# State-space mixer, then gated causal attention, with residuals and RMS normalization

A Trainium2 kernel in Tile, and a series of changes to it. Each change is traced through the code, then its result is given.

The kernel streams weight tiles from DRAM on `SP`, splits each into a high and a low F32R part with `ACT` and `DVE`, and multiplies them on `PE` into five main PSUM banks, unit by unit in the order of `units`. The smaller work (convolution, decay matrices, norms, rotary embedding, attention) is written as generators in `Side`, which `some` advances between matmuls according to a modelled clock and `force` advances without regard to it. The dictionary `st` carries the flags by which one generator or block waits for another while the program is being written out. Tiles of the tags in `Slots` are taken and given back by hand, and three PSUM banks of tag `s` serve the side work. Semaphores follow from the order in which accesses to a tile are written, so a read sees the writes that stand before it in that order.

## The inputs

The reference program's inputs, by name, type and shape:

~~~text
x: float32 [1, 256, 2048]
a_norm_g: float32 [1, 2048]
a_w_in: float32 [1, 2048, 10304]
a_conv_w: float32 [1, 4, 6144]
a_conv_b: float32 [1, 6144]
a_dt_bias: float32 [1, 64]
a_A_log: float32 [1, 64]
a_D: float32 [1, 64]
a_gnorm_g: float32 [1, 4096]
a_w_out: float32 [1, 4096, 2048]
kv_norm_g: float32 [2048]
w_kv: float32 [2048, 4096]
b_norm_g: float32 [1, 2048]
b_w_in: float32 [1, 2048, 4096]
b_w_out: float32 [1, 2048, 2048]
final_norm_g: float32 [2048]
~~~

## The kernel

This version passes the check below.

~~~python
import math
from contextlib import ExitStack
import concourse.bass as bass
import concourse.tile as tile
from concourse import mybir
from concourse._compat import with_exitstack
from concourse.masks import make_identity
F32 = mybir.dt.float32
F32R = mybir.dt.float32r
I32 = mybir.dt.int32
AF = mybir.ActivationFunctionType
OP = mybir.AluOpType
P = 128
L = 256
D = 2048
DI = 4096
CONV = 6144
NIN = 10304
G = 8
NH = 16
NEG = -1.0e30
EPS = 1e-5
RAW_BUFS = 3
HI_BUFS = 5
LOOK = 3
MAIN_BANKS = 5
LAG = 1500.0
LAG_END = -500.0
CATCH_UP = 0.5
MARGIN = 300.0
ORDER = "B0 d0 C0 x0 z0 x1 z1 x2 z2 x3 z3 B1 C1 x4 o0 z4 o1 x5 o2 z5 o3 x6 o10 z6 o11 x7 o12 z7 o13 p0 p1 p2 p3".split()
COPY = 3000.0
CROSS = 180.0
class Slots:
    def __init__(self, pool, sizes, banks=None):
        self.pool, self.banks, self.held = pool, banks, {}
        self.shape = {t: shape for t, (shape, _) in sizes.items()}
        self.idle = {t: list(range(n)) for t, (_, n) in sizes.items()}
    def free(self, tag):
        return len(self.idle[tag])
    def take(self, tag):
        assert self.idle[tag], tag
        i = self.idle[tag].pop(0)
        t = self.pool.tile(self.shape[tag], F32, name=tag, tag=f"{tag}{i}", bufs=1)
        self.held[t.tensor.name] = tag, i
        if self.banks is not None:
            self.banks.add(t.tensor.name)
        return t
    def give(self, name):
        tag, i = self.held.pop(name)
        self.idle[tag].append(i)
class Clock:
    def __init__(self):
        self.writes, self.reads, self.last, self.banks = {}, {}, 0.0, set()
    def part(self, a):
        if a.tensor.name in self.banks:
            return a.tensor.name, 0, 0
        row = a.ap[0][0]
        first = a.offset % row if row else a.offset
        return a.tensor.name, first, first + sum(step * (n - 1) for step, n in a.ap[1:])
    def after(self, log, part, engine):
        name, lo, hi = part
        return max([end + (engine.latency if by is engine else CROSS) for x, y, end, by in log.get(name, ())
                    if x <= hi and y >= lo], default=0.0)
    def put(self, log, part, end, engine):
        name, lo, hi = part
        log[name] = [e for e in log.get(name, ()) if e[0] < lo or e[1] > hi][-7:] + [(lo, hi, end, engine)]
class Paced:
    def __init__(self, clock, engine, cost, latency):
        self.clock, self.engine, self.cost, self.latency, self.ns = clock, engine, cost, latency, 0.0
    def __getattr__(self, name):
        call = getattr(self.engine, name)
        def run(out, *args, **kw):
            c = self.clock
            ins = [c.part(a) for a in (*args, *kw.values()) if isinstance(a, bass.AP)]
            to = c.part(out)
            start = max([self.ns, c.after(c.writes, to, self), c.after(c.reads, to, self)]
                        + [c.after(c.writes, i, self) for i in ins])
            self.ns = c.last = start + self.cost(name, out, args, kw)
            c.put(c.writes, to, self.ns, self)
            for i in ins:
                c.put(c.reads, i, self.ns, self)
            return call(out, *args, **kw)
        return run
class Side:
    def __init__(self, engines, lag):
        self.gens, self.engines, self.lag = [], engines, lag
    def add(self, gen, ready=None):
        self.gens.append([gen, ready, 0.0])
    def advance(self, entry):
        gen, ready, _ = entry
        if ready is not None and not ready():
            return 0
        before = [e.ns for e in self.engines]
        at = 0.0
        try:
            entry[1] = next(gen)
            if isinstance(entry[1], float):
                at, entry[1] = entry[1], None
        except StopIteration:
            self.gens.remove(entry)
        entry[2] = max([e.ns for e, b in zip(self.engines, before) if e.ns > b], default=at)
        return 1
    def some(self, most):
        PE = self.engines[0]
        for entry in list(self.gens):
            if most <= 0 or any(e.ns > PE.ns + self.lag() for e in self.engines):
                return
            if entry[2] <= PE.ns - MARGIN:
                most -= self.advance(entry)
    def step(self):
        return sum([self.advance(entry) for entry in list(self.gens)])
@with_exitstack
def trunk_kernel(ctx: ExitStack, tc: tile.TileContext, x, a_norm_g, a_w_in, a_conv_w, a_conv_b,
                 a_dt_bias, a_A_log, a_D, a_gnorm_g, a_w_out, kv_norm_g, w_kv, b_norm_g, b_w_in,
                 b_w_out, final_norm_g, rope_cs, out):
    nc = tc.nc
    clock = Clock()
    def is_ap(v):
        return isinstance(v, bass.AP)
    def pe_cost(name, out, args, kw):
        n = math.prod(out.shape[1:])
        if name == "transpose":
            return n / 1.2
        if kw["rhs"].dtype == F32R:
            return n / 2.4 + 2.0
        return 4 * n / 2.4 * (0.56 if out.shape[0] == 64 else 1.02)
    def act_cost(name, out, args, kw):
        fixed = 50.0 if args[0].tensor.name in clock.banks else 93.0
        return math.prod(out.shape[1:]) / 1.2 + fixed + 94.0 * sum(
            is_ap(kw.get(k)) for k in ("scale", "bias", "accum_out"))
    def dve_cost(name, out, args, kw):
        n = max(math.prod(a.shape[1:]) for a in (out, *filter(is_ap, args)))
        scalars = {"tensor_scalar": args[1:3], "scalar_tensor_tensor": args[1:2]}.get(name, ())
        return n / 0.96 + 69.0 + 60.0 * sum(map(is_ap, scalars))
    PE = Paced(clock, nc.tensor, pe_cost, 0.0)
    ACT = Paced(clock, nc.scalar, act_cost, 143.0)
    DVE = Paced(clock, nc.vector, dve_cost, 127.0)
    POOL, SP = nc.gpsimd, nc.sync
    def dram(t, offset, ap):
        return bass.AP(tensor=t.tensor, offset=t.offset + offset, ap=ap)
    const = ctx.enter_context(tc.tile_pool(name="const", bufs=1))
    big = ctx.enter_context(tc.tile_pool(name="big", bufs=1))
    wts = ctx.enter_context(tc.tile_pool(name="wts", bufs=RAW_BUFS))
    hbm = ctx.enter_context(tc.tile_pool(name="hbm", bufs=1, space=bass.MemoryType.DRAM))
    psum = ctx.enter_context(tc.tile_pool(name="psum", bufs=1, space=bass.MemoryType.PSUM))
    scratch = ExitStack()
    work = scratch.enter_context(tc.tile_pool(name="ssd", bufs=2, reuse_waits="tile"))
    S = [Slots(work, {"half": ([P, L], 2), "u": ([P, 4, L], 2), "xs": ([P, 4, L], 3), "xd": ([P, 2, 512], 1),
                      "cb": ([P, 384], 4), "em": ([P, 2, 384], 2), "z": ([P, 4, L], 1), "yt": ([P, 4, L], 2)})]
    banks = Slots(psum, {"s": ([P, 512], 8 - MAIN_BANKS)}, clock.banks)
    ctx.enter_context(tc.manual_schedule())
    left = [0.0]
    side = Side([PE, ACT, DVE], lambda: min(LAG, LAG_END + CATCH_UP * (left[0] - PE.ns)))
    def of(tag):
        return banks if tag in banks.shape else S[0]
    def can(*tags):
        return lambda: all(of(t).free(t) > 0 for t in tags)
    def take(tag):
        return of(tag).take(tag)
    freed = []
    def give(*tiles):
        for t in tiles:
            name = t.tensor.name
            freed.append((banks if name in banks.held else S[0], name, clock.last))
    def settle(until):
        for f in [f for f in freed if f[2] <= until]:
            f[0].give(f[1])
            freed.remove(f)
    def force(until):
        settle(math.inf)
        while not until():
            assert side.step(), "side work waits for itself"
            settle(math.inf)
    def some(most):
        settle(PE.ns - MARGIN)
        side.some(most)
    def copied(t):
        copies[0] = max(PE.ns, copies[0]) + 1000.0
        clock.put(clock.writes, clock.part(t), copies[0] + COPY, POOL)
        return copies[0] + COPY
    def make_room(tag):
        force(can(tag))
    blocks = []
    def block(w, ncols, col, ks, operand, form, evac, key, begin=None):
        blocks.append(dict(w=w, ncols=ncols, col=col, ks=ks, operand=operand, form=form, evac=evac, key=key,
                           begin=begin))
    units = []
    def lay_out():
        for b in blocks:
            ks = b["ks"][::8 if b["form"] == "dt" else 2]
            if b["form"] == "rows":
                units.extend([(b, k, None) for k in ks[:3]] + [(b, k, j) for j in (0, 1) for k in ks[3:]])
            else:
                units.extend((b, k, None) for k in ks)
        def late(first, n, m):
            i = next(i for i, u in enumerate(units) if u[0] is first)
            p, q = units[i:i + n], units[i + n:i + 2 * n]
            units[i:i + 2 * n] = p[:n - m] + q[:n - m] + p[n - m:] + q[n - m:]
        late(blocks[n_out], 8, 2)
        late(blocks[n_fin], 8, 2)
    RAW, HI, LO = {}, {}, {}
    loads, copies, ended = [0.0], [0.0], {}
    def load(u):
        if u >= len(units) or units[u][2] == 1:
            return
        b, k, _ = units[u]
        if b["form"] == "dt":
            if k:
                RAW[u] = RAW[u - 1]
                return
            t = wts.tile([P, 16, 64], F32, name="raw_dt", tag="raw")
            src = dram(b["w"], b["col"], [[b["ncols"], P], [P * b["ncols"], 16], [1, 64]])
        else:
            t = wts.tile([P, 2, 512], F32, name="raw", tag="raw")
            src = dram(b["w"], k * P * b["ncols"] + b["col"], [[b["ncols"], P], [P * b["ncols"], 2], [1, 512]])
        SP.dma_start(t, src)
        RAW[u] = t
        loads[0] = max(loads[0], ACT.ns, DVE.ns) + 1400.0
        clock.put(clock.writes, clock.part(t), loads[0] + 2000.0, SP)
    def split(u):
        b, k, j = units[u]
        if j == 1:
            HI[u], LO[u] = HI.pop(("kept", k)), LO.pop(("kept", k))
            return lambda: None
        t = RAW.pop(u)
        shape = [P, 8, 128] if b["form"] == "dt" else [P, 2, 512]
        hi = wts.tile(shape, F32R, name="hi", tag="hi", bufs=HI_BUFS)
        lo = wts.tile(shape, F32R, name="lo", tag="lo", bufs=HI_BUFS)
        HI[u], LO[u] = hi, lo
        if j == 0:
            HI["kept", k], LO["kept", k] = hi, lo
        if b["form"] == "dt":
            t = t[:, k:k + 8, None, :].to_broadcast([P, 8, 2, 64])
            hi, lo = (v.rearrange("p k (c j) -> p k c j", c=2) for v in (hi, lo))
        ACT.ns = max(ACT.ns, ended.get(u - HI_BUFS, 0.0))
        ACT.activation(hi, t, AF.Copy)
        return lambda: DVE.tensor_sub(lo, t, hi.bitcast(F32))
    accs = {}
    def bank(name):
        t = psum.tile([P, 512], F32, name=name, tag="mm", bufs=MAIN_BANKS)
        clock.banks.add(t.tensor.name)
        return t
    def products(u):
        b, k, row = units[u]
        acc = accs.setdefault(id(b), {})
        hi, lo, k0, k1 = HI.pop(u), LO.pop(u), b["ks"][0], b["ks"][-1]
        last = k + (7 if b["form"] == "dt" else 1) == k1
        if b["form"] == "dt":
            if k == 0:
                acc[0] = bank("ps_dt")
            for i in range(8):
                xo = b["operand"](k + i)
                PE.matmul(acc[0], lhsT=hi[:, i, :], rhs=xo, start=k + i == 0, stop=False)
                PE.matmul(acc[0][:, :L], lhsT=lo[:, i, :], rhs=xo[:, :L], start=False, stop=k + i == 15)
            if last:
                b["evac"](acc[0], 0)
            some(4)
            return
        rows = (0, 1) if row is None else (row,)
        for j in range(4) if b["form"] == "w" else rows:
            if k == k0:
                acc[j] = bank("ps")
            for i in range(2):
                xo = b["operand"](k + i)
                first, end = k + i == k0, k + i == k1
                if b["form"] == "w":
                    PE.matmul(acc[j], lhsT=hi[:, i, j * P:(j + 1) * P], rhs=xo, start=first, stop=False)
                    PE.matmul(acc[j][:, :L], lhsT=lo[:, i, j * P:(j + 1) * P], rhs=xo[:, :L], start=False, stop=end)
                else:
                    xh, xl = xo[:, j * P:(j + 1) * P], xo[:, L + j * P:L + (j + 1) * P]
                    PE.matmul(acc[j], lhsT=xh, rhs=hi[:, i, :], start=first, stop=False)
                    PE.matmul(acc[j], lhsT=xh, rhs=lo[:, i, :], start=False, stop=False)
                    PE.matmul(acc[j], lhsT=xl, rhs=hi[:, i, :], start=False, stop=end)
                    if not end:
                        some(2)
            if last:
                b["evac"](acc[j], j)
            if u < 8 and j % 2 == 0:
                next(prep, None)
            some(2)
    def halves(ps, scale=1.0):
        t = take("half")
        ACT.activation(t, ps[:, L:2 * L], AF.Copy, scale=scale)
        S[0].give(t.tensor.name)
        return ps[:, :L], t
    ga = const.tile([16, P], F32, name="ga")
    SP.dma_start(ga, dram(a_norm_g, 0, [[P, 16], [1, P]]))
    xl = [big.tile([P, D], F32, name=f"xl{t}", tag=f"y{4 + t}") for t in range(2)]
    xv = x[0].rearrange("(t p) d -> p t d", p=P)
    for h in range(4):
        for t in range(2):
            SP.dma_start(xl[t][:, h * 512:(h + 1) * 512], xv[:, t, h * 512:(h + 1) * 512])
    ident = const.tile([P, P], F32, name="ident")
    make_identity(nc, ident)
    vec = const.tile([112, P], F32, name="vec")
    row = 0
    for src, n in ((a_conv_b, 48), (a_gnorm_g, 32), (kv_norm_g, 16), (b_norm_g, 16)):
        POOL.dma_start(vec[row:row + n, :], dram(src, 0, [[P, n], [1, P]]))
        row += n
    em = take("em")
    cwr = em[:, 0, :256].rearrange("p (a b) -> p a b", a=2)[:96]
    POOL.dma_start(cwr, dram(a_conv_w, 0, [[P, 96], [96 * P, 2], [1, P]]))
    dta = const.tile([P, 2], F32, name="dta")
    for h in range(2):
        POOL.dma_start(dta[h * 64:(h + 1) * 64, 0:1], dram(a_dt_bias, 0, [[1, 64], [1, 1]]))
        POOL.dma_start(dta[h * 64:(h + 1) * 64, 1:2], dram(a_A_log, 0, [[1, 64], [1, 1]]))
    dr = const.tile([32, 2], F32, name="dr")
    POOL.dma_start(dr, dram(a_D, 0, [[2, 32], [1, 2]]))
    tri = const.tile([P, 384], F32, name="tri", tag="c0")
    POOL.memset(tri, 1.0)
    for c in (0, 256):
        POOL.affine_select(out=tri[:, c:c + P], in_=tri[:, c:c + P], compare_op=OP.is_ge, fill=0.0, base=0,
                           pattern=[[1, P]], channel_multiplier=-1)
    def rsqrt(t, count):
        v, h, y, a = (t[:, i, :] for i in range(4))
        DVE.tensor_scalar(v, v, 1.0 / count, EPS, op0=OP.mult, op1=OP.add)
        if DVE.ns > PE.ns:
            yield
        DVE.tensor_scalar(y.bitcast(I32), v.bitcast(I32), 1, None, op0=OP.logical_shift_right)
        DVE.tensor_scalar(h, v, -0.5, None, op0=OP.mult)
        if DVE.ns > PE.ns:
            yield
        DVE.tensor_scalar(y.bitcast(I32), y.bitcast(I32), -1, 0x5F3759DF, op0=OP.mult, op1=OP.add)
        if DVE.ns > PE.ns:
            yield
        for _ in range(3):
            DVE.tensor_mul(a, y, y)
            if DVE.ns > PE.ns:
                yield
            DVE.tensor_mul(a, a, h)
            if DVE.ns > PE.ns:
                yield
            DVE.scalar_tensor_tensor(y, a, 1.5, y, op0=OP.add, op1=OP.mult)
            if DVE.ns > PE.ns:
                yield
    def at_once(gen):
        for _ in gen:
            pass
    g_a = const.tile([P, 16], F32, name="g_a")
    pa = take("s")
    PE.transpose(pa[:, :16], ga, ident[:16, :16])
    ACT.activation(g_a, pa[:, :16], AF.Copy)
    banks.give(pa.tensor.name)
    ss = const.tile([P, 2, 4], F32, name="ss")
    early = big.tile([P, 2, 1024], F32, name="early", tag="y6")
    for h in range(4):
        ACT.activation(early[:, 0, :512], xl[0][:, h * 512:(h + 1) * 512], AF.Square, accum_out=ss[:, 0, h:h + 1])
        v = xl[1][:, h * 512:(h + 1) * 512]
        DVE.scalar_tensor_tensor(early[:, 1, :512], v, 1.0, v, op0=OP.mult, op1=OP.mult, accum_out=ss[:, 1, h:h + 1])
    nt = const.tile([P, 4, 2], F32, name="nt0")
    DVE.tensor_reduce(nt[:, 0, :], ss, axis=mybir.AxisListType.X, op=OP.add)
    at_once(rsqrt(nt, D))
    r0 = nt[:, 2, :]
    gv = const.tile([P, 112], F32, name="gv")
    cbias = const.tile([P, 48], F32, name="cbias")
    g_gn, g_kv, g_b = gv[:, 48:80], gv[:, 80:96], gv[:, 96:112]
    dw = const.tile([32, 2, 64], F32, name="dw")
    Dv = const.tile([P, 32], F32, name="Dv")
    cw = const.tile([P, 192], F32, name="cw")
    negA = const.tile([P, 1], F32, name="negA")
    def parameters():
        p = take("s")
        PE.transpose(p[:, 0:32], dw.rearrange("p a b -> p (a b)"), ident[:32, :32])
        PE.transpose(p[:, 128:224], cwr[:, 0, :], ident[:96, :96])
        PE.transpose(p[:, 224:320], cwr[:, 1, :], ident[:96, :96])
        PE.transpose(p[:, 320:432], vec, ident[:112, :112])
        ACT.activation(Dv, p[:, 0:32], AF.Copy)
        ACT.activation(cw, p[:, 128:320], AF.Copy, scale=0.5)
        ACT.activation(gv, p[:, 320:432], AF.Copy)
        give(p, em)
        DVE.tensor_scalar(cbias, gv[:, 0:48], 0.5, None, op0=OP.mult)
        ACT.activation(negA, dta[:, 1:2], AF.Exp)
        DVE.tensor_scalar(negA, negA, -1.0, None, op0=OP.mult)
    def operand(dst, v, gain):
        ACT.activation(dst[:, :L], v, AF.Copy, scale=gain)
        DVE.scalar_tensor_tensor(dst[:, L:], v, gain, dst[:, :L].bitcast(F32), op0=OP.mult, op1=OP.subtract)
    def operands(dst, v):
        ACT.activation(dst[:, :, :L], v, AF.Copy)
        DVE.tensor_sub(dst[:, :, L:], v, dst[:, :, :L].bitcast(F32))
    hT = big.tile([P, 16, 2 * L], F32R, name="hT", tag="op")
    yn = {}
    st = {}
    def h_gen():
        for k in range(16):
            if k % 4 == 0:
                c = slice(k * P, (k + 4) * P)
                DVE.tensor_scalar(xl[0][:, c], xl[0][:, c], r0[:, 0:1], None, op0=OP.mult)
                ACT.activation(xl[1][:, c], xl[1][:, c], AF.Copy, scale=r0[:, 1:2])
            p = take("s")[:, :L]
            for t in range(2):
                PE.transpose(p[:, t * P:(t + 1) * P], xl[t][:, k * P:(k + 1) * P], ident)
            operand(hT[:, k, :], p, g_a[:, k:k + 1])
            st["h", k] = True
            banks.give(p.tensor.name)
            yield
    def dt_evac(ps, j):
        a, t = halves(ps)
        w = big.tile([P, 5, L], F32, name="dtw", tag="y7")
        DVE.scalar_tensor_tensor(w[:, 0, :], a, dta[:, 0:1], t, op0=OP.add, op1=OP.add)
        side.add(dt_gen(w))
    def dt_gen(w):
        u, m, e, s, s2 = (w[:, i, :] for i in range(5))
        DVE.scalar_tensor_tensor(m, u, -1.0, u, op0=OP.mult, op1=OP.min)
        yield
        ACT.activation(e, m, AF.Exp)
        yield
        DVE.tensor_scalar(m, e, 2.0, None, op0=OP.add)
        DVE.reciprocal(s2, m)
        DVE.tensor_mul(s, e, s2)
        yield
        DVE.tensor_mul(s2, s, s)
        DVE.tensor_scalar(m, s2, 1.0 / 17, None, op0=OP.mult)
        for n in range(7, 0, -1):
            DVE.scalar_tensor_tensor(m, m, 1.0 / (2 * n + 1), s2, op0=OP.add, op1=OP.mult)
            if n % 2:
                yield
        DVE.scalar_tensor_tensor(m, m, 1.0, s, op0=OP.add, op1=OP.mult)
        DVE.tensor_scalar(e, u, 0.0, None, op0=OP.max)
        dt = s2
        DVE.scalar_tensor_tensor(dt, m, 2.0, e, op0=OP.mult, op1=OP.add)
        yield
        a, b = m, e
        DVE.tensor_scalar(a, dt, negA, None, op0=OP.mult)
        n = 1
        while n < L:
            DVE.tensor_add(b[:, n:], a[:, n:], a[:, :L - n])
            DVE.tensor_copy(b[:, :n], a[:, :n])
            a, b = b, a
            n *= 2
            if n in (4, 16, 64):
                yield
        yield
        AC = hbm.tile([64, L], F32, name="AC")
        POOL.dma_start(AC, a[64:128, :])
        st["AC"] = AC
        DVE.tensor_copy(b[64:128, :], a[64:128, :])
        DVE.tensor_copy(b[0:64, :], dt[0:64, :])
        yield can("s")
        p = take("s")[:, :L].rearrange("p (t c) -> p t c", t=2)
        for t in range(2):
            PE.transpose(p[:, t, :], b[:, t * P:(t + 1) * P], ident)
        yield
        dal = const.tile([P, 2, P], F32, name="dal", tag="c2")
        ACT.activation(dal, p, AF.Copy)
        give(p)
        st["dal"] = dal
    def conv_gen(u, c, key, group=None):
        v = take("xs")
        for j in range(4):
            k = 3 * 48 + c + j
            ACT.activation(v[:, j, :], u[:, j, :], AF.Identity, bias=cbias[:, c + j:c + j + 1], scale=cw[:, k:k + 1])
        for i in (1, 2, 3):
            yield
            for j in range(4):
                k = (3 - i) * 48 + c + j
                DVE.scalar_tensor_tensor(v[:, j, i:], u[:, j, :L - i], cw[:, k:k + 1], v[:, j, i:],
                                         op0=OP.mult, op1=OP.add)
        yield
        ACT.activation(u, v, AF.Tanh)
        yield
        DVE.scalar_tensor_tensor(v, u, 1.0, v, op0=OP.add, op1=OP.mult)
        give(u)
        st[key] = v
        if group is None:
            return
        yield lambda: "dal" in st and can("xd")()
        xd = take("xd")
        for i in (0, 2):
            yield can("s")
            p = take("s").rearrange("p (t c) -> p t c", t=2)
            for e in range(2):
                for t in range(2):
                    PE.transpose(p[:, t, e * P:(e + 1) * P], v[:, i + e, t * P:(t + 1) * P], ident)
            yield
            h = 2 * (c + i)
            DVE.tensor_mul(xd[:, :, i * P:(i + 2) * P].rearrange("p t (h c) -> p t h c", h=4),
                           p.rearrange("p t (h c) -> p t h c", h=4),
                           st["dal"][:, :, h:h + 4, None].to_broadcast([P, 2, 4, 64]))
            give(p)
        st["xd", group] = xd
    def conv_evac(c, key, group=None):
        def evac(ps, j):
            if j == 0:
                make_room("u")
                st["u"] = take("u")
            u = st["u"]
            a, t = halves(ps)
            DVE.tensor_add(u[:, j, :], a, t)
            if j == 3:
                side.add(conv_gen(u, c, key, group), can("xs"))
        return evac
    def cb_gen(q):
        B, C = st.pop(("B", q)), st.pop(("C", q))
        for j in range(4):
            yield can("s", "cb")
            p, cb = take("s")[:, :384], take("cb")
            PE.matmul(p[:, 0:256], lhsT=B[:, j, 0:P], rhs=C[:, j, :], start=True, stop=True)
            PE.matmul(p[:, 256:384], lhsT=B[:, j, P:L], rhs=C[:, j, P:L], start=True, stop=True)
            yield
            DVE.tensor_mul(cb, p, tri)
            give(p)
            st["cb", 4 * q + j] = cb
        give(B, C)
    def c_evac(q):
        base = conv_evac(40 + 4 * q, ("C", q))
        def evac(ps, j):
            base(ps, j)
            if j == 3:
                side.add(cb_gen(q), lambda: ("B", q) in st and ("C", q) in st)
        return evac
    def pair_gen(g, j):
        c = 4 * g + j
        E = take("em")
        AC = st["AC"]
        R = bass.AP(tensor=AC.tensor, offset=AC.offset + 2 * c * L, ap=[[0, P], [L, 2], [1, L]])
        POOL.dma_start(E[:, :, :L], R)
        yield copied(E)
        yield lambda: "dal" in st
        dal = st["dal"]
        for h in range(2):
            a = 64 + 2 * c + h
            ACT.activation(E[:, h, 256:384], E[:, h, P:L], AF.Relu, bias=dal[:, 1, a:a + 1], scale=-1.0)
            ACT.activation(E[:, h, 0:256], E[:, h, 0:256], AF.Relu, bias=dal[:, 0, a:a + 1], scale=-1.0)
        ACT.activation(E, E, AF.Exp, scale=-1.0)
        yield lambda: ("cb", g) in st
        DVE.tensor_mul(E, E, st["cb", g][:, None, :].to_broadcast([P, 2, 384]))
        yield lambda: ("xd", g) in st and can("s")() and (("y", g) in st or can("yt")())
        xd, xs = st["xd", g], st["xs", g]
        q = take("s")[:, :L]
        for h in range(2):
            PE.matmul(q[h * 64:(h + 1) * 64, :], lhsT=xd[:, 0, j * P + h * 64:j * P + (h + 1) * 64],
                      rhs=E[:, h, 0:256], start=True, stop=False)
        for h in range(2):
            PE.matmul(q[h * 64:(h + 1) * 64, P:L], lhsT=xd[:, 1, j * P + h * 64:j * P + (h + 1) * 64],
                      rhs=E[:, h, 256:384], start=False, stop=True)
        give(E)
        if ("y", g) not in st:
            st["y", g], st["n", g] = take("yt"), 0
        yield
        y = st["y", g][:, j, :]
        DVE.scalar_tensor_tensor(y, xs[:, j, :], Dv[:, c:c + 1], q, op0=OP.mult, op1=OP.add)
        give(q)
        st["x", g] = st.get(("x", g), 0) + 1
        if st["x", g] == 4:
            give(xs, xd, st["cb", g])
        yield lambda: ("z", g) in st
        z = st["z", g]
        DVE.tensor_mul(y, y, z[:, j, :])
        st["n", g] += 1
        if st["n", g] == 4:
            give(z)
    def norm_gen(g):
        y = st.pop(("y", g))
        yield can("u")
        s = take("u")
        ACT.activation(s, y, AF.Square)
        yield
        DVE.tensor_add(s[:, 0:2, :], s[:, 0:2, :], s[:, 2:4, :])
        DVE.tensor_add(s[:, 0, :], s[:, 0, :], s[:, 1, :])
        yield can("s")
        p = take("s")[:, :L].rearrange("p (t c) -> p t c", t=2)
        for t in range(2):
            PE.transpose(p[:, t, :], s[:, 0, t * P:(t + 1) * P], ident)
        give(s)
        yield
        v = const.tile([P, 4, 2], F32, name=f"nt{g % 2}")
        DVE.tensor_reduce(v[:, 0, :], p, axis=mybir.AxisListType.X, op=OP.add)
        give(p)
        yield
        yield from rsqrt(v, 512)
        r = v[:, 2, :]
        yield can("s")
        R = take("s")[:, :L]
        for t in range(2):
            PE.transpose(R[:, t * P:(t + 1) * P], r[:, t:t + 1].to_broadcast([P, P]), ident)
        yield
        for j in range(4):
            DVE.scalar_tensor_tensor(y[:, j, :], y[:, j, :], g_gn[:, 4 * g + j:4 * g + j + 1], R,
                                     op0=OP.mult, op1=OP.mult)
        give(R)
        yn[g] = big.tile([P, 4, 2 * L], F32R, name=f"yn{g}", tag=f"y{g % 6}")
        yield
        operands(yn[g], y)
        give(y)
        for j in range(4):
            st["yn", 4 * g + j] = True
    def z_gen(z, g):
        th = take("u")
        ACT.activation(th, z, AF.Tanh)
        yield
        DVE.scalar_tensor_tensor(z, th, 1.0, z, op0=OP.add, op1=OP.mult)
        give(th)
        st["z", g] = z
    def z_evac(g):
        def evac(ps, j):
            if j == 0:
                make_room("z")
                st["za"] = take("z")
            z = st["za"]
            a, t = halves(ps, 0.5)
            DVE.scalar_tensor_tensor(z[:, j, :], a, 0.5, t, op0=OP.mult, op1=OP.add)
            if j == 3:
                side.add(z_gen(z, g), can("u"))
        return evac
    def x_evac(g):
        base = conv_evac(4 * g, ("xs", g), g)
        def evac(ps, i):
            base(ps, i)
            if i < 3:
                return
            for j in range(4):
                side.add(pair_gen(g, j), lambda: "AC" in st and can("em")())
            side.add(norm_gen(g), lambda: st.get(("n", g)) == 4)
        return evac
    def h_op(k):
        return hT[:, k, :]
    B = {}
    def open_b():
        force(lambda: not side.gens)
        scratch.close()
        p = scratch.enter_context(tc.tile_pool(name="att", bufs=2, reuse_waits="tile"))
        B["p"] = p
        S[0] = Slots(p, {"half": ([P, L], 2), "u": ([P, 2, L], 3), "q": ([P, 2, L], 2), "rt": ([P, 2, L], 1),
                         "Es": ([P, 2, 384], 2), "m": ([P, 16], 2), "PT": ([P, 2, 384], 1), "z": ([P, 2, L], 4)})
        B["x1T"] = [p.tile([P, 8, L], F32, name=f"x1T{i}", tag=f"V{i}", bufs=1) for i in range(2)]
        cs = p.tile([P, 2, L], F32, name="cs", bufs=1)
        POOL.dma_start(cs, rope_cs)
        B["cs"] = cs
        negm = const.tile([P, L], F32, name="negm", tag="c1")
        POOL.memset(negm, 0.0)
        POOL.affine_select(out=negm[:, P:], in_=negm[:, P:], compare_op=OP.is_ge, fill=NEG, base=0,
                           pattern=[[-1, P]], channel_multiplier=1)
        B["negm"] = negm
    def load_x1():
        B["x1"] = [big.tile([P, D], F32, name=f"x1{t}", tag=f"y{6 + t}") for t in range(2)]
        for t in range(2):
            POOL.dma_start(B["x1"][t], xv[:, t])
    def x1_gen(n):
        p, x1 = B["p"], B["x1"]
        for k in range(4 * n, 4 * n + 4):
            yield can("s")
            q = take("s")[:, :L]
            for t in range(2):
                PE.transpose(q[:, t * P:(t + 1) * P], x1[t][:, k * P:(k + 1) * P], ident)
            if k < 4 * n + 2:
                t = k - 4 * n
                s = p.tile([P, 512], F32, name="sqs", tag="bx", bufs=1)
                ACT.activation(s, x1[t][:, n * 512:(n + 1) * 512], AF.Square, accum_out=ss[:, t, n:n + 1])
                st["squares", n, t] = True
            yield
            operand(B["kvop"][:, k, :], q, g_kv[:, k:k + 1])
            st["kv", k] = True
            ACT.activation(B["x1T"][k // 8][:, k % 8, :], q, AF.Copy)
            give(q)
    def out_evac(n, last):
        def evac(ps, t):
            v = B["x1"][t][:, n * 512:(n + 1) * 512]
            DVE.tensor_add(v, ps, v)
            if t == 0 or not last:
                return
            if n == 0:
                B["kvop"] = big.tile([P, 16, 2 * L], F32R, name="kvop", tag="op")
            side.add(x1_gen(n))
            if n == 3:
                side.add(r1_gen())
                B["K"] = [big.tile([P, 8, L], F32, name=f"K{i}", tag=f"y{4 + i}") for i in range(2)]
        return evac
    def r1_gen():
        yield lambda: all(("squares", n, t) in st for n in range(4) for t in range(2))
        p = B["p"]
        r1 = p.tile([P, 4, 2], F32, name="r1", bufs=1)
        DVE.tensor_reduce(r1[:, 0, :], ss, axis=mybir.AxisListType.X, op=OP.add)
        yield
        yield from rsqrt(r1, D)
        r1 = r1[:, 2, :]
        B["r1"] = r1
        yield can("s")
        R = take("s")[:, :L]
        for t in range(2):
            PE.transpose(R[:, t * P:(t + 1) * P], r1[:, t:t + 1].to_broadcast([P, P]), ident)
        yield
        rB = const.tile([P, L], F32, name="rB", tag="c0")
        ACT.activation(rB, R, AF.Copy)
        give(R)
        yield
        csr = const.tile([P, 2, L], F32, name="csr", tag="c2")
        DVE.tensor_mul(csr, B["cs"], rB[:, None, :].to_broadcast([P, 2, L]))
        B["csr"] = csr
        bop = [big.tile([P, 4, 2 * L], F32R, name=f"bop{i}", tag=f"y{i}") for i in range(4)]
        B["bop"] = bop
        for k in range(0, 16, 2):
            yield
            w = B["x1T"][k // 8][:, k % 8:k % 8 + 2, :]
            for e in range(2):
                DVE.scalar_tensor_tensor(w[:, e, :], w[:, e, :], g_b[:, k + e:k + e + 1], rB, op0=OP.mult, op1=OP.mult)
            yield
            operands(bop[k // 4][:, k % 4:k % 4 + 2, :], w)
            st["b", k] = st["b", k + 1] = True
        B["V"] = [p.tile([P, 2, 1024], F32, name=f"V{i}", tag=f"V{i}", bufs=1) for i in range(2)]
    for name in ORDER:
        kind, i = name[0], int(name[1:])
        if kind == "d":
            block(a_w_in, NIN, DI + CONV, range(16), h_op, "dt", dt_evac, "h")
        elif kind in "BCxz":
            col = {"B": 2 * DI, "C": 2 * DI + 1024, "x": DI, "z": 0}[kind] + 512 * i
            evac = {"B": lambda q: conv_evac(32 + 4 * q, ("B", q)), "C": c_evac, "x": x_evac, "z": z_evac}[kind](i)
            block(a_w_in, NIN, col, range(16), h_op, "w", evac, "h", load_x1 if name == "z2" else None)
        else:
            n = i % 10
            ks = range(8 * (i // 10), 8 * (i // 10) + 8) if kind == "o" else range(16, 32)
            if name == "p0":
                n_out = len(blocks)
            block(a_w_out, D, 512 * n, ks, lambda k: yn[k // 4][:, k % 4, :], "x", out_evac(n, kind == "p"), "yn")
    def rope(dst, u, cs):
        tmp = take("rt")
        cos, sin = (cs[:, i, None, :].to_broadcast([P, 2, L]) for i in range(2))
        DVE.tensor_mul(tmp[0:64], u[64:128], sin[64:128])
        DVE.tensor_mul(tmp[64:128], u[0:64], sin[0:64])
        DVE.tensor_mul(dst, u, cos)
        DVE.tensor_add(dst, dst, tmp)
        S[0].give(tmp.tensor.name)
    def sums(ps, j):
        if j % 2 == 0:
            make_room("u")
            st["u"] = take("u")
        u = st["u"]
        a, t = halves(ps)
        DVE.tensor_add(u[:, j % 2, :], a, t)
        return u
    def k_evac(n):
        def gen(u, h):
            rope(B["K"][h // 8][:, h % 8:h % 8 + 2, :], u, B["csr"])
            give(u)
            st["k", h] = True
            return
            yield
        def evac(ps, j):
            u = sums(ps, j)
            if j % 2:
                side.add(gen(u, 4 * n + j - 1), lambda: "csr" in B)
        return evac
    def v_evac(n):
        def evac(ps, t):
            ACT.activation(B["V"][n // 2][:, t, n % 2 * 512:(n % 2 + 1) * 512], ps, AF.Copy,
                           scale=B["r1"][:, t:t + 1])
            if n == 3 and t:
                B["oop"] = big.tile([P, 16, 2 * L], F32R, name="oop", tag="op")
        return evac
    scale = float(P) ** -0.5
    def att_gen(u, h0):
        negm = B["negm"]
        q = take("q")
        rope(q, u, B["cs"])
        give(u)
        yield lambda: ("k", h0) in st and can("Es", "m")()
        E, m = take("Es"), take("m")
        Kh = [B["K"][h0 // 8][:, h0 % 8 + e, :] for e in range(2)]
        Vh = [B["V"][h0 // 8][:, :, (h0 % 8 + e) * P:(h0 % 8 + e + 1) * P] for e in range(2)]
        for e in range(2):
            yield can("s")
            Sc = take("s")[:, :384]
            PE.matmul(Sc[:, 0:128], lhsT=q[:, e, 0:P], rhs=Kh[e][:, 0:P], start=True, stop=True)
            PE.matmul(Sc[:, 128:384], lhsT=q[:, e, P:L], rhs=Kh[e], start=True, stop=True)
            if e:
                give(q)
            yield
            DVE.tensor_tensor_reduce(E[:, e, 0:128], Sc[:, 0:128], negm[:, P:], 1.0, NEG, OP.add, OP.max,
                                     m[:, 2 * e:2 * e + 1])
            DVE.tensor_tensor_reduce(E[:, e, 128:384], Sc[:, 128:384], negm, 1.0, NEG, OP.add, OP.max,
                                     m[:, 2 * e + 1:2 * e + 2])
            give(Sc)
        DVE.tensor_scalar(m[:, 4:8], m[:, 0:4], -scale, None, op0=OP.mult)
        yield
        for e in range(2):
            for i, c in enumerate((slice(0, 128), slice(128, 384))):
                a = 2 * e + i
                ACT.activation(E[:, e, c], E[:, e, c], AF.Exp, bias=m[:, 4 + a:5 + a], scale=scale,
                               accum_out=m[:, 8 + a:9 + a])
        yield
        DVE.reciprocal(m[:, 12:16], m[:, 8:12])
        for e in range(2):
            for i, c in enumerate((slice(0, 128), slice(128, 384))):
                a = 12 + 2 * e + i
                DVE.tensor_scalar(E[:, e, c], E[:, e, c], m[:, a:a + 1], None, op0=OP.mult)
        yield can("PT")
        W = take("PT")
        for e in range(2):
            yield can("s")
            T = take("s")[:, :384]
            for i in range(3):
                PE.transpose(T[:, i * P:(i + 1) * P], E[:, e, i * P:(i + 1) * P], ident)
            yield
            ACT.activation(W[:, e, :], T, AF.Copy)
            give(T)
        give(E, m)
        yield can("s")
        o = take("s").rearrange("p (e l) -> p e l", e=2)
        for e in range(2):
            PE.matmul(o[:, e, :], lhsT=Vh[e][:, 0, :], rhs=W[:, e, 0:256], start=True, stop=False)
            PE.matmul(o[:, e, P:L], lhsT=Vh[e][:, 1, :], rhs=W[:, e, 256:384], start=False, stop=True)
        give(W)
        yield
        if ("z", h0) in st:
            z = st.pop(("z", h0))
            DVE.tensor_mul(z, o, z)
            give(o)
        else:
            yield can("z")
            z = take("z")
            ACT.activation(z, o, AF.Copy)
            give(o)
            yield lambda: ("z", h0) in st
            gate = st.pop(("z", h0))
            DVE.tensor_mul(z, z, gate)
            give(gate)
        yield
        operands(B["oop"][:, h0:h0 + 2, :], z)
        give(z)
        st["op", h0] = st["op", h0 + 1] = True
    def q_evac(n):
        def evac(ps, j):
            u = sums(ps, j)
            if j % 2:
                side.add(att_gen(u, 4 * n + j - 1), can("q"))
        return evac
    def gate_gen(z, h0):
        th = take("u")
        ACT.activation(th, z, AF.Tanh)
        yield
        DVE.scalar_tensor_tensor(z, th, 1.0, z, op0=OP.add, op1=OP.mult)
        give(th)
        st["z", h0] = z
    def zb_evac(n):
        def evac(ps, j):
            if j % 2 == 0:
                make_room("z")
                st["za"] = take("z")
            z = st["za"]
            a, t = halves(ps, 0.5)
            DVE.scalar_tensor_tensor(z[:, j % 2, :], a, 0.5, t, op0=OP.mult, op1=OP.add)
            if j % 2:
                side.add(gate_gen(z, 4 * n + j - 1), can("u"))
        return evac
    def b_op(k):
        return B["bop"][k // 4][:, k % 4, :]
    for n in range(4):
        block(w_kv, 2 * D, 512 * n, range(16), lambda k: B["kvop"][:, k, :], "w", k_evac(n), "kv")
    for n in range(4):
        block(w_kv, 2 * D, D + 512 * n, range(16), lambda k: B["kvop"][:, k, :], "x", v_evac(n), "kv")
    for kind, n in ("z0", "q0", "z1", "q1", "z2", "q2", "q3", "z3"):
        n = int(n)
        if kind == "q":
            block(b_w_in, 2 * D, 512 * n, range(16), b_op, "w", q_evac(n), "b")
        else:
            block(b_w_in, 2 * D, D + 512 * n, range(16), b_op, "w", zb_evac(n), "b")
    def fin_add(n, t, ps):
        v = B["x1"][t][:, n * 512:(n + 1) * 512]
        DVE.tensor_add(v, ps, v)
        s = B["p"].tile([P, 512], F32, name="sqf", tag="bx", bufs=1)
        ACT.activation(s, v, AF.Square, accum_out=ss[:, t, n:n + 1])
        return v
    def fin_evac(n):
        def evac(ps, t):
            if n == 0 and t == 0:
                B["gf"] = big.tile([P, D], F32, name="gf", tag="y0")
                POOL.dma_start(B["gf"], dram(final_norm_g, 0, [[0, P], [1, D]]))
            v = fin_add(n, t, ps)
            DVE.tensor_mul(v, v, B["gf"][:, n * 512:(n + 1) * 512])
        return evac
    def fin_part():
        p = B["p"].tile([P, 2], F32, name="part", bufs=1)
        DVE.tensor_reduce(p, ss[:, :, 0:3], axis=mybir.AxisListType.X, op=OP.add)
        B["part"] = p
    def last_evac(ps, t):
        if t == 0:
            fin_part()
        v, gf = fin_add(3, t, ps), B["gf"]
        w = B["p"].tile([P, 4, 1], F32, name="sfin", bufs=2)
        DVE.tensor_add(w[:, 0, :], ss[:, t, 3:4], B["part"][:, t:t + 1])
        at_once(rsqrt(w, D))
        r = w[:, 2, :]
        o = B["x1"][t]
        for c in (0, 512):
            ACT.activation(o[:, c:c + 512], o[:, c:c + 512], AF.Copy, scale=r)
        DVE.scalar_tensor_tensor(v, v, r, gf[:, 1536:], op0=OP.mult, op1=OP.mult)
        DVE.tensor_scalar(o[:, 1024:1536], o[:, 1024:1536], r, None, op0=OP.mult)
        for c in (0, 1536, 1024, 512):
            SP.dma_start(dram(out, t * P * D + c, [[D, P], [1, 512]]), o[:, c:c + 512])
    n_fin = len(blocks)
    for n in range(4):
        block(b_w_out, D, 512 * n, range(16), lambda k: B["oop"][:, k, :], "rows" if n == 3 else "x",
              last_evac if n == 3 else fin_evac(n), "op")
    lay_out()
    first_p = next(i for i, u in enumerate(units) if u[0] is blocks[n_out])
    for u in range(RAW_BUFS):
        load(u)
    warm = take("s")
    for h in range(4):
        PE.matmul(warm, lhsT=ident, rhs=xl[1][:, h * 512:(h + 1) * 512], start=True, stop=True)
    for i in range(2):
        PE.matmul(warm, lhsT=ident, rhs=RAW[0][:, i, :], start=True, stop=True)
    banks.give(warm.tensor.name)
    prep = h_gen()
    rest_of_first = split(0)
    load(RAW_BUFS)
    next(prep)
    rest_of_first()
    next(prep)
    next(prep)
    begun = 1
    for u in range(len(units)):
        while begun <= min(u + (1 if u < 6 else LOOK), len(units) - 1):
            split(begun)()
            load(begun + RAW_BUFS)
            begun += 1
        if u == 2:
            DVE.tensor_copy(dw, dr[:, :, None].to_broadcast([32, 2, 64]))
        if u == 6:
            parameters()
        b, k, _ = units[u]
        need = b["key"], k + (7 if b["form"] == "dt" else 1)
        if need not in st:
            force(lambda: need in st)
        if b["begin"] is not None and k == 0:
            b["begin"]()
        if u == first_p + 12:
            open_b()
        rest = (b["ks"][-1] + 1 - k) * (0.32e3 if b["form"] == "dt" else 1.28e3) * (0.5 if b["form"] == "rows" else 1.0)
        left[0] = PE.ns + rest
        products(u)
        ended[u] = PE.ns
    scratch.close()
_INS = ['x', 'a_norm_g', 'a_w_in', 'a_conv_w', 'a_conv_b', 'a_dt_bias', 'a_A_log', 'a_D', 'a_gnorm_g', 'a_w_out',
        'kv_norm_g', 'w_kv', 'b_norm_g', 'b_w_in', 'b_w_out', 'final_norm_g']
_OUTS = [((1, 256, 2048), 'float32')]
def _rope_table():
    import numpy as _np
    f = _np.float32
    inv = f(10000.0) ** (-_np.arange(0, 128, 2, dtype=f) / f(128))
    ang = _np.arange(256, dtype=f)[:, None] * inv[None, :]
    cos, sin = _np.cos(ang).T, _np.sin(ang).T
    return _np.ascontiguousarray(_np.stack([_np.concatenate([cos, cos]), _np.concatenate([sin, -sin])], axis=1),
                                 dtype=f)
def kernel(**inputs):
    import numpy as _np
    import concourse.bacc as _bacc
    import concourse.tile as _tile
    from concourse import mybir as _mybir
    from concourse.bass_utils import run_bass_kernel_spmd as _run
    nc = _bacc.Bacc("TRN2", target_bir_lowering=False, num_devices=1)
    arrays, args = {}, []
    named = [(name, _np.ascontiguousarray(inputs[name])) for name in _INS] + [("rope_cs", _rope_table())]
    for name, a in named:
        arrays[f"in_{name}_dram"] = a
        args.append(nc.dram_tensor(f"in_{name}_dram", a.shape, _mybir.dt.from_np(a.dtype), kind="ExternalInput").ap())
    for i, (shape, dtype) in enumerate(_OUTS):
        dt = _mybir.dt.from_np(_np.dtype(dtype))
        args.append(nc.dram_tensor(f"out_{i}_dram", shape, dt, kind="ExternalOutput").ap())
    with _tile.TileContext(nc) as tc:
        trunk_kernel(tc, *args)
    r = _run(nc, [arrays], core_ids=[0])
    got = tuple(r.results[0][f"out_{i}_dram"] for i in range(len(_OUTS)))
    return got[0]
~~~

## The check

Each version is built for the chip and then run in the instruction-level simulator with its race detector on. The run must end, and the outputs must be finite and agree with the reference within bounds. A version can fail by a data race (a PSUM bank conflict among them), a semaphore race, a deadlock, NaN or inf, wrong values, a read of memory that it has not written, or a refusal by the build. The simulator fills memory that was never written with NaN and refuses most reads of bytes that still belong to an earlier tile. Tile gives a tile its slot at its first write; tiles of one tag take their slots in the order in which the code first writes them, while other ready work may be reordered; a deadlock over slots is found when the kernel is built.

## Change 1, to the kernel above

~~~diff
--- before.py
+++ after.py
@@ -667,7 +667,7 @@
                 B["K"] = [big.tile([P, 8, L], F32, name=f"K{i}", tag=f"y{4 + i}") for i in range(2)]
         return evac
     def r1_gen():
-        yield lambda: all(("squares", n, t) in st for n in range(4) for t in range(2))
+        yield
         p = B["p"]
         r1 = p.tile([P, 4, 2], F32, name="r1", bufs=1)
         DVE.tensor_reduce(r1[:, 0, :], ss, axis=mybir.AxisListType.X, op=OP.add)
~~~

The change replaces the condition at the head of `r1_gen`, which named all eight `("squares", n, t)` flags, with a bare `yield`. Two things are to be checked: whether every `AF.Square` activation of `x1_gen` that fills `ss` is issued before the `DVE.tensor_reduce` into `r1` reads `ss`, and whether every slice of `x1T` is written by `x1_gen` before `r1_gen` scales it.

`out_evac` adds `x1_gen(3)` to `gens` and `r1_gen()` right behind it, and a pass of `some` or `step` advances an entry at most once. `x1_gen(3)` stops at `yield can("s")`, issues its square for `t = 0` in the second advance, stops at `can("s")` in the third and issues the square for `t = 1` in the fourth. `r1_gen` stops at the bare `yield` and issues `DVE.tensor_reduce` in its second advance. Its `entry[2]` is still 0.0, while `x1_gen(3)`, after its first square, must in `some` let `PE.ns` pass its `ACT` time by `MARGIN`; a `step` gives each of the two one advance. The reduce therefore stands before the write of `ss[:, 1, 3:4]` and reads what startup left there, the sum over the last 512 columns of `xl[1]`.

Slices 12 to 15 of `x1T` are copied in advances 3, 5, 7 and 9 of `x1_gen(3)`. `r1_gen` scales them no sooner than its nineteenth and twenty-first, so that place holds.

The stale, finite sum enters `r1` for rows 128 to 255, then `rB`, `csr` and the scale in `v_evac`. Keys, values, queries and gates of those rows get a wrong factor.

Verdict: it gives wrong values.

Result: the version gave wrong values.

~~~text
output 0 (1, 256, 2048): relative error 4.107e-01 (under 2e-2 is asked for); farthest at (0, 204, 1701): 271.83502197265625 for -291.4700927734375
~~~

## Change 2, to the kernel above

~~~diff
--- before.py
+++ after.py
@@ -623,7 +623,7 @@
         B["p"] = p
         S[0] = Slots(p, {"half": ([P, L], 2), "u": ([P, 2, L], 3), "q": ([P, 2, L], 2), "rt": ([P, 2, L], 1),
                          "Es": ([P, 2, 384], 2), "m": ([P, 16], 2), "PT": ([P, 2, 384], 1), "z": ([P, 2, L], 4)})
-        B["x1T"] = [p.tile([P, 8, L], F32, name=f"x1T{i}", tag=f"V{i}", bufs=1) for i in range(2)]
+        B["V"] = [p.tile([P, 2, 1024], F32, name=f"V{i}", bufs=1) for i in range(2)]
         cs = p.tile([P, 2, L], F32, name="cs", bufs=1)
         POOL.dma_start(cs, rope_cs)
         B["cs"] = cs
@@ -636,13 +636,16 @@
         B["x1"] = [big.tile([P, D], F32, name=f"x1{t}", tag=f"y{6 + t}") for t in range(2)]
         for t in range(2):
             POOL.dma_start(B["x1"][t], xv[:, t])
+    def x1_tile(k):
+        q = take("s")[:, :L]
+        for t in range(2):
+            PE.transpose(q[:, t * P:(t + 1) * P], B["x1"][t][:, k * P:(k + 1) * P], ident)
+        return q
     def x1_gen(n):
         p, x1 = B["p"], B["x1"]
         for k in range(4 * n, 4 * n + 4):
             yield can("s")
-            q = take("s")[:, :L]
-            for t in range(2):
-                PE.transpose(q[:, t * P:(t + 1) * P], x1[t][:, k * P:(k + 1) * P], ident)
+            q = x1_tile(k)
             if k < 4 * n + 2:
                 t = k - 4 * n
                 s = p.tile([P, 512], F32, name="sqs", tag="bx", bufs=1)
@@ -651,7 +654,6 @@
             yield
             operand(B["kvop"][:, k, :], q, g_kv[:, k:k + 1])
             st["kv", k] = True
-            ACT.activation(B["x1T"][k // 8][:, k % 8, :], q, AF.Copy)
             give(q)
     def out_evac(n, last):
         def evac(ps, t):
@@ -690,14 +692,16 @@
         bop = [big.tile([P, 4, 2 * L], F32R, name=f"bop{i}", tag=f"y{i}") for i in range(4)]
         B["bop"] = bop
         for k in range(0, 16, 2):
-            yield
-            w = B["x1T"][k // 8][:, k % 8:k % 8 + 2, :]
+            w = p.tile([P, 2, L], F32, name="bx", tag="bx", bufs=1)
             for e in range(2):
-                DVE.scalar_tensor_tensor(w[:, e, :], w[:, e, :], g_b[:, k + e:k + e + 1], rB, op0=OP.mult, op1=OP.mult)
+                yield can("s")
+                q = x1_tile(k + e)
+                yield
+                DVE.scalar_tensor_tensor(w[:, e, :], q, g_b[:, k + e:k + e + 1], rB, op0=OP.mult, op1=OP.mult)
+                give(q)
             yield
             operands(bop[k // 4][:, k % 4:k % 4 + 2, :], w)
             st["b", k] = st["b", k + 1] = True
-        B["V"] = [p.tile([P, 2, 1024], F32, name=f"V{i}", tag=f"V{i}", bufs=1) for i in range(2)]
     for name in ORDER:
         kind, i = name[0], int(name[1:])
         if kind == "d":
~~~

The change drops `x1T`, allocates `V` in `open_b`, and has `r1_gen` transpose `x1` a second time through the new `x1_tile` and scale it into a tile of tag `bx`. Two things are to be checked: whether the single `bx` slot passes between `sqs`, `w` and `sqf` only after each holder's last access, and whether `x1` still holds the unmodified residual at each `x1_tile` call.

Tag `bx` has `bufs=1`. `x1_gen` makes eight `sqs` tiles; each is only written, by one `AF.Square`, and its flag is set in the same advance. `r1_gen` opens with the wait on all eight flags, so its first `w` is written after the eighth square. Its eight `w` tiles follow one another: two `scalar_tensor_tensor` writes, the reads in `operands`, then the next tile. `sqf` is first written in `fin_add`, at a block end that needs `("op", 15)`. That flag comes from block `q3`, whose last unit needs `("b", 15)`, set behind the eighth `operands`. The holders come in code order, each complete before the next first write, so the slot passes cleanly.

`out_evac` adds `x1_gen(n)` once the last block of column group `n` has added its row half `t = 1`, and the four `k` of `x1_gen(n)` lie in those 512 columns. `r1_gen` transposes only after all eight squares, hence after all four groups. The next writer of `x1` is `fin_add`, which by the same chain follows the sixteenth `x1_tile` of `r1_gen`. Every call reads the finished residual.

Verdict: it passes the check.

Result: the version passed the check.

## Change 3, on top of change 2

~~~diff
--- before.py
+++ after.py
@@ -293,9 +293,9 @@
             SP.dma_start(xl[t][:, h * 512:(h + 1) * 512], xv[:, t, h * 512:(h + 1) * 512])
     ident = const.tile([P, P], F32, name="ident")
     make_identity(nc, ident)
-    vec = const.tile([112, P], F32, name="vec")
+    vec = const.tile([P, P], F32, name="vec")
     row = 0
-    for src, n in ((a_conv_b, 48), (a_gnorm_g, 32), (kv_norm_g, 16), (b_norm_g, 16)):
+    for src, n in ((a_conv_b, 48), (a_gnorm_g, 32), (a_norm_g, 16), (kv_norm_g, 16), (b_norm_g, 16)):
         POOL.dma_start(vec[row:row + n, :], dram(src, 0, [[P, n], [1, P]]))
         row += n
     em = take("em")
@@ -315,33 +315,22 @@
     def rsqrt(t, count):
         v, h, y, a = (t[:, i, :] for i in range(4))
         DVE.tensor_scalar(v, v, 1.0 / count, EPS, op0=OP.mult, op1=OP.add)
-        if DVE.ns > PE.ns:
-            yield
+        yield
         DVE.tensor_scalar(y.bitcast(I32), v.bitcast(I32), 1, None, op0=OP.logical_shift_right)
         DVE.tensor_scalar(h, v, -0.5, None, op0=OP.mult)
-        if DVE.ns > PE.ns:
-            yield
+        yield
         DVE.tensor_scalar(y.bitcast(I32), y.bitcast(I32), -1, 0x5F3759DF, op0=OP.mult, op1=OP.add)
-        if DVE.ns > PE.ns:
-            yield
+        yield
         for _ in range(3):
             DVE.tensor_mul(a, y, y)
-            if DVE.ns > PE.ns:
-                yield
+            yield
             DVE.tensor_mul(a, a, h)
-            if DVE.ns > PE.ns:
-                yield
+            yield
             DVE.scalar_tensor_tensor(y, a, 1.5, y, op0=OP.add, op1=OP.mult)
-            if DVE.ns > PE.ns:
-                yield
+            yield
     def at_once(gen):
         for _ in gen:
             pass
-    g_a = const.tile([P, 16], F32, name="g_a")
-    pa = take("s")
-    PE.transpose(pa[:, :16], ga, ident[:16, :16])
-    ACT.activation(g_a, pa[:, :16], AF.Copy)
-    banks.give(pa.tensor.name)
     ss = const.tile([P, 2, 4], F32, name="ss")
     early = big.tile([P, 2, 1024], F32, name="early", tag="y6")
     for h in range(4):
@@ -352,23 +341,25 @@
     DVE.tensor_reduce(nt[:, 0, :], ss, axis=mybir.AxisListType.X, op=OP.add)
     at_once(rsqrt(nt, D))
     r0 = nt[:, 2, :]
-    gv = const.tile([P, 112], F32, name="gv")
+    gv = const.tile([P, P], F32, name="gv")
+    pv = take("s")
+    PE.transpose(pv[:, :P], vec, ident)
+    ACT.activation(gv, pv[:, :P], AF.Copy)
+    banks.give(pv.tensor.name)
     cbias = const.tile([P, 48], F32, name="cbias")
-    g_gn, g_kv, g_b = gv[:, 48:80], gv[:, 80:96], gv[:, 96:112]
+    g_gn, g_a, g_kv, g_b = gv[:, 48:80], gv[:, 80:96], gv[:, 96:112], gv[:, 112:128]
     dw = const.tile([32, 2, 64], F32, name="dw")
     Dv = const.tile([P, 32], F32, name="Dv")
     cw = const.tile([P, 192], F32, name="cw")
     negA = const.tile([P, 1], F32, name="negA")
     def parameters():
         p = take("s")
+        DVE.tensor_copy(dw, dr[:, :, None].to_broadcast([32, 2, 64]))
         PE.transpose(p[:, 0:32], dw.rearrange("p a b -> p (a b)"), ident[:32, :32])
         PE.transpose(p[:, 128:224], cwr[:, 0, :], ident[:96, :96])
         PE.transpose(p[:, 224:320], cwr[:, 1, :], ident[:96, :96])
-        PE.transpose(p[:, 320:432], vec, ident[:112, :112])
         ACT.activation(Dv, p[:, 0:32], AF.Copy)
         ACT.activation(cw, p[:, 128:320], AF.Copy, scale=0.5)
-        ACT.activation(gv, p[:, 320:432], AF.Copy)
-        give(p, em)
         DVE.tensor_scalar(cbias, gv[:, 0:48], 0.5, None, op0=OP.mult)
         ACT.activation(negA, dta[:, 1:2], AF.Exp)
         DVE.tensor_scalar(negA, negA, -1.0, None, op0=OP.mult)
~~~

The change loads `a_norm_g` into `vec`, transposes `vec` into `gv` earlier, makes every `yield` in `rsqrt` unconditional, copies `dw` inside `parameters`, and removes `give(p, em)` there. Two things are to be checked: whether the `s` banks and `em` tiles idle after `parameters` suffice for every later `take`, and whether the slices `g_gn`, `g_a`, `g_kv` and `g_b` match the row order of `vec`.

The Trainium skill's PSUM page gives eight banks; `MAIN_BANKS = 5` leaves three `s`, and `em` has two tiles. `parameters` keeps one of each. `h_gen` returns its bank within one advance; every later `take("s")` follows `can("s")`, and no generator asks for a second bank while holding one. Only `att_gen` holds a bank over another tag, `can("z")`. `gens` serves earlier entries first, and two `Es` and one `PT` leave at most one earlier `att_gen` still short of its `o`; the others give their `z` tiles back without another bank. The one idle `em` goes to `pair_gen` entries in list order. Its holder waits for `dal`, `cb`, `xd`, `s` or `yt`, none of which needs `em`: earlier groups' pairs have already given `E`, and `ORDER` puts the `z` block of group g-2 before `x` of g. Two banks and one `em` suffice.

The rows of `vec` are 0-47, 48-79, 80-95, 96-111 and 112-127. The transpose makes row r column r of `gv`, matching `cbias`, `g_gn`, `g_a`, `g_kv` and `g_b`. `gv` is written before `h_gen` reads `g_a`.

`dw` is written before its transpose, and the extra yields leave the order inside `rsqrt` alone.

Verdict: it passes the check.

Result: the version passed the check.

## Change 4, on top of change 2

~~~diff
--- before.py
+++ after.py
@@ -669,7 +669,7 @@
                 B["K"] = [big.tile([P, 8, L], F32, name=f"K{i}", tag=f"y{4 + i}") for i in range(2)]
         return evac
     def r1_gen():
-        yield lambda: all(("squares", n, t) in st for n in range(4) for t in range(2))
+        yield
         p = B["p"]
         r1 = p.tile([P, 4, 2], F32, name="r1", bufs=1)
         DVE.tensor_reduce(r1[:, 0, :], ss, axis=mybir.AxisListType.X, op=OP.add)
~~~

The change replaces the wait of `r1_gen` on the eight `("squares", n, t)` flags with a bare `yield`. Two things are to be checked: whether the single `bx` slot is passed between the `sqs` tiles of `x1_gen` and the `w` tiles of `r1_gen` without overlapping use, and whether all eight columns of `ss` hold the new sums when `DVE.tensor_reduce` reads them into `r1`.

Tag `bx` has `bufs=1`, and a `w` occupies it from its first `scalar_tensor_tensor` to the reads in `operands`. The last `sqs` is written in the fourth advance of `x1_gen(3)`: stop at `can("s")`, square for `t = 0`, stop at `can("s")`, square for `t = 1`. `r1_gen` writes its first `w` no sooner than its eighth advance, behind the reduce, `rsqrt`, `R`, `rB`, `csr` and an `x1_tile`. `x1_gen(3)` stands ahead of it in `gens`, and a pass advances an entry at most once. The eight `sqs` precede the first `w`, so the slot is handed over cleanly.

The reduce itself is the second advance of `r1_gen`, and the bare `yield` leaves it no condition and an `entry[2]` of 0.0. `x1_gen(3)` has by then issued only one of its two squares, and in `some` its third advance waits until `PE.ns` is `MARGIN` past that square's `ACT` time; a `step` gives each of the two one advance. `ss[:, 1, 3:4]` thus still holds the startup sum over columns 1536 to 2047 of `x`, and `tensor_reduce` reads it.

That sum is finite but belongs to `x`, not `x1`. `r1` is wrong for rows 128 to 255, and `rB`, `csr` and `v_evac` spread it.

Verdict: it gives wrong values.

Result: the version gave wrong values.

~~~text
output 0 (1, 256, 2048): relative error 4.107e-01 (under 2e-2 is asked for); farthest at (0, 204, 1701): 271.83575439453125 for -291.47491455078125
~~~
